# A change to a kernel

A Trainium2 kernel in raw Bass. Each change is traced through the code before it is run; then its result is given, and at the end why.

## The inputs

From the reference program:

~~~python
D_MODEL = 1024
BATCH = 1
SEQ = 1024
DEPTH = 1
POOL_WINDOWS = (2, 4, 8, 16)
POOL_GROUPS = len(POOL_WINDOWS)
POOL_WIDTH = D_MODEL
POOL_GROUP_DIM = POOL_WIDTH // POOL_GROUPS
SSM_EXPAND = 2
SSM_INNER = SSM_EXPAND * D_MODEL
SSM_HEAD_DIM = 64
SSM_HEADS = SSM_INNER // SSM_HEAD_DIM
SSM_GROUPS = 8
SSM_HEADS_PER_GROUP = SSM_HEADS // SSM_GROUPS
SSM_STATE = 128
SSM_CONV = 4
SSM_CHUNK = 128
SSM_CONV_DIM = SSM_INNER + 2 * SSM_GROUPS * SSM_STATE
SSM_NORM_GROUP = SSM_INNER // SSM_GROUPS
N_BRANCHES = 2
SPLITS = (
    POOL_WIDTH,
    POOL_WIDTH + SSM_INNER,
    POOL_WIDTH + SSM_INNER + SSM_CONV_DIM,
    POOL_WIDTH + SSM_INNER + SSM_CONV_DIM + SSM_HEADS,
    POOL_WIDTH + SSM_INNER + SSM_CONV_DIM + SSM_HEADS + D_MODEL,
)
IN_COLS = POOL_WIDTH + SSM_INNER + SSM_CONV_DIM + SSM_HEADS + N_BRANCHES * D_MODEL
PEER_HEADS = 8
PEER_KEYS = 128
PEER_EXPERTS = PEER_KEYS * PEER_KEYS
PEER_QUERY = 256
PEER_HALF = PEER_QUERY // 2
PEER_TOPK = 16
def setup_inputs(seed: int = 0) -> dict:
    key = jax.random.key(seed)
    ks = jax.random.split(key, 20)
    f32 = jnp.float32
    nrm = lambda k, shape, scale: jax.random.normal(k, shape, f32) * scale
    dt0 = jnp.exp(jax.random.uniform(ks[6], (DEPTH, SSM_HEADS), f32)
                  * (math.log(0.1) - math.log(0.001)) + math.log(0.001))
    return {
        "x": nrm(ks[0], (BATCH, SEQ, D_MODEL), 1.0),
        "w_in": nrm(ks[1], (DEPTH, D_MODEL, IN_COLS), D_MODEL ** -0.5),
        "pool_w": nrm(ks[2], (DEPTH, POOL_GROUPS, POOL_GROUP_DIM, POOL_GROUP_DIM), POOL_GROUP_DIM ** -0.5),
        "pool_scale": 1.0 + nrm(ks[3], (DEPTH, POOL_WIDTH), 0.02),
        "conv_w": nrm(ks[4], (DEPTH, SSM_CONV, SSM_CONV_DIM), SSM_CONV ** -0.5),
        "conv_b": nrm(ks[5], (DEPTH, SSM_CONV_DIM), 0.02),
        "dt_bias": dt0 + jnp.log(-jnp.expm1(-dt0)),
        "a_log": jnp.log(jax.random.uniform(ks[7], (DEPTH, SSM_HEADS), f32, 1.0, 16.0)),
        "d_skip": 1.0 + nrm(ks[8], (DEPTH, SSM_HEADS), 0.02),
        "ssm_norm_w": 1.0 + nrm(ks[9], (DEPTH, SSM_INNER), 0.02),
        "ssm_out": nrm(ks[10], (DEPTH, SSM_INNER, D_MODEL), SSM_INNER ** -0.5),
        "w_out": nrm(ks[11], (DEPTH, D_MODEL, D_MODEL), D_MODEL ** -0.5 * DN_BETA),
        "ln1_g": 1.0 + nrm(ks[12], (DEPTH, D_MODEL), 0.02),
        "ln1_b": nrm(ks[13], (DEPTH, D_MODEL), 0.02),
        "w_q": nrm(ks[14], (DEPTH, D_MODEL, PEER_HEADS * PEER_QUERY), D_MODEL ** -0.5),
        "sub_keys": nrm(ks[15], (DEPTH, 2, PEER_KEYS, PEER_HALF), PEER_HALF ** -0.5),
        "expert_u": nrm(ks[16], (DEPTH, PEER_EXPERTS, D_MODEL), D_MODEL ** -0.5),
        "expert_v": nrm(ks[17], (DEPTH, PEER_EXPERTS, D_MODEL), DN_BETA),
        "ln2_g": 1.0 + nrm(ks[18], (DEPTH, D_MODEL), 0.02),
        "ln2_b": nrm(ks[19], (DEPTH, D_MODEL), 0.02),
    }
def setup_inputs(seed=0):
    import zlib
    import numpy as np
    out = dict(_drawn_inputs(seed))
    spreads = {}
    factors = {'pool_scale': 3.237, 'd_skip': 3.517, 'ssm_norm_w': 2.791, 'ln2_g': 2.907, 'ln2_b': 2.842}
    for name, (base, spread) in spreads.items():
        noise = np.random.default_rng([zlib.crc32(name.encode()), seed]).standard_normal(out[name].shape)
        drawn = base * np.exp(spread * noise) if base else spread * noise
        out[name] = __import__('jax').numpy.asarray(drawn.astype(out[name].dtype))
    for name, factor in factors.items():
        out[name] = (out[name] * factor).astype(out[name].dtype)
    return out
~~~

## The kernel

This version passes the check below. Parts that the changes do not touch are left out, as marked.

~~~python
from contextlib import ExitStack
import concourse.bass as bass
from concourse import mybir
ALU = mybir.AluOpType
ACT = mybir.ActivationFunctionType
AX = mybir.AxisListType
F32 = mybir.dt.float32
U32 = mybir.dt.uint32
BF16 = mybir.dt.bfloat16
ds = bass.ds
P = 128
SEQ = 1024
D = 1024
KD = D // P
T = 256
NT = T // P
CHUNK = (1, 1, 2, 2, 2)
NC = len(CHUNK)
TILES = SEQ // P
FIRST = [sum(CHUNK[:c]) for c in range(NC + 1)]
WINDOWS = (2, 4, 8, 16)
HALO = 16
INNER = 2 * D
HEADS = 32
HD = 64
GROUPS = 8
HG = HEADS // GROUPS
GW = HG * HD
TAPS = 4
PH = 8
KEYS = 128
TOPK = 16
UNITS = NT * PH
CANDIDATES = ((1, 0, 0, 8), (1, 1, 0, 4), (0, 0, 2, 6), (0, 1, 2, 2),
              (1, 0, 8, 8), (1, 1, 4, 4), (0, 0, 8, 8), (0, 1, 4, 4), (1, 2, 2, 3), (0, 2, 3, 2), (1, 3, 3, 1))
FIRST_CAND = sum(n for _, _, _, n in CANDIDATES[:4])
NCAND = sum(n for _, _, _, n in CANDIDATES)
ALPHA = 2.0 ** 0.25
EPS = 1e-5
NEG = -1e30
LOWEST = -3.4028234663852886e38
RING = 4
AJ = 4
BA, BC, BW, BD = 8 * AJ, 12, 4, 8
BLOCKS = BA + BC + BW + BD
MA, MC, MW, MD = 12, 8, 4, 8
TA, TW, TD = 12, 4, 8
ROWS = 12
DIAGS = 8
LEAD = 28
PAIRED = 800
GROUP = 4
LEAD2 = 7
WIDE = 10
AHEAD = 5
TILE = PH * TOPK
PAIRS = TILES * TILE
WIDTHS = ((128, 28, 16, 42, 24), (40, 6, 6, 12, 12), (88, 16, 10, 34, 32), (124, 26, 16, 40, 38), (128, 28, 16, 42, 42))
EARLY = 24
BEGIN = [EARLY + sum(map(sum, WIDTHS[1:c])) - (0 if c else sum(WIDTHS[0])) for c in range(NC)]
END = EARLY + sum(map(sum, WIDTHS[1:]))
PA, PC, PW, PD = 32, 7, 16, 42
ATC = AJ * PA
ATW = ATC + 4 * PC
ATD = ATW + PW
EDGES = (0, ATC, ATW, ATD, ATD + PD, ATD + 2 * PD)
def step(c, off):
    stage = max(n for n in range(5) if EDGES[n] <= max(off, 0))
    length = EDGES[stage + 1] - EDGES[stage]
    return BEGIN[c] + sum(WIDTHS[c][:stage]) + (off - EDGES[stage]) * WIDTHS[c][stage] // length
def position(p):
    c = max(c for c in range(NC) if BEGIN[c] <= p)
    at = p - BEGIN[c]
    for stage, width in enumerate(WIDTHS[c]):
        if at < width:
            return c, EDGES[stage] + at * (EDGES[stage + 1] - EDGES[stage]) // width
        at -= width
def step_of_v(q):
    if q >= PAIRED:
        return q + LEAD2
    return min(q + LEAD, PAIRED)
DECAYS = (7, 8, 10, 11)
CONV = (0, 1, 3, 4)
FILL = 3
def made_main(c, m):
    if CHUNK[c] == NT:
        return True
    if m < AJ * MA:
        return m % MA not in DECAYS[2:]
    return not AJ * MA + MC + 2 <= m < AJ * MA + MC + 4
def made_turn(c, m):
    if m < AJ * TA:
        return not (c < FILL and m % TA in CONV or CHUNK[c] < NT and m % TA in (6, 9))
    return CHUNK[c] == NT or not AJ * TA + 2 <= m < AJ * TA + 4
def ordinals(made, n):
    table, total = [], 0
    for c in range(NC):
        table.append([])
        for m in range(n):
            table[c].append(total)
            total += made(c, m)
    return table + [[total]]
MAIN_AT = ordinals(made_main, AJ * MA + MC + MW + MD)
TURN_AT = ordinals(made_turn, AJ * TA + TW + TD)
def where(q):
    tile = q // TILE
    c = max(c for c in range(NC) if FIRST[c] <= tile)
    return c, tile - FIRST[c], q // TOPK - FIRST[c] * PH
def share_of_pe(p):
    if p >= END:
        return 0.6
    c, off = position(p)
    if off < ATC:
        return SHARES[c][0] if off % PA >= 19 else 0.0
    if off < ATW:
        return 0.0
    if off < ATD:
        return SHARES[c][1]
    return SHARES[c][2] if off < ATD + 30 else SHARES[c][3]
SHARES = ((0.0, 0.0, 0.0, 0.0), (0.0, 0.4, 0.75, 1.0), (0.0, 0.4, 0.75, 1.0), (0.4, 0.4, 0.75, 1.0), (0.4, 0.4, 0.75, 1.0))
def assign_rows():
    on_pe, due = [], 0.0
    for q in range(PAIRS):
# ... lines 124 to 128 left out
        elif edge:
            due = min(due, 1.0)
    order, count = [], {True: 0, False: 0}
    at = 0
# ... lines 133 to 146 left out
SETTLE = 6
def spans_of_bank():
    found = []
    for c in range(NC):
# ... lines 151 to 153 left out
        while p < end:
            stop = min(end, (p // TILE + 1) * TILE)
            if stop - p > SETTLE:
                found.append((c, first, p, stop))
# ... lines 158 to 160 left out
BANKED = spans_of_bank()
ON_PE, ORDER, BOTH = assign_rows()
PLACE = {(table, q): n for n, (table, q, _, _) in enumerate(ORDER)}
SCAN_ROWS, ZY_ROWS = 3, 2
GUESTS = SCAN_ROWS + ZY_ROWS
ENTER, LEAVE = 8, 4
def step_of(n):
    table, q, _, _ = ORDER[n]
    return step_of_v(q) if table else q
def guest_span(c, g):
    begin = step(c, ATW if g < SCAN_ROWS else ATD) + ENTER
    return max(begin, 0), BEGIN[c + 1] - LEAVE if c + 1 < NC else PAIRED + 1
def assign_buffers():
    used, place_of, before, entry = {}, [], [], {}
    for n in range(len(ORDER)):
        p = step_of(n)
        free = list(range(ROWS))
        for g in range(GUESTS):
            for c in range(NC):
                begin, end = guest_span(c, g)
                if begin <= p < end:
                    free.append(ROWS + g)
                    front = c
        b = min(free, key=lambda b: used[b][-1] if b in used else b - 1000)
        before.append(used[b][-1] if b in used else None)
        place_of.append((b, len(used.setdefault(b, []))))
        used[b].append(n)
# ... lines 188 to 190 left out
BUFFER_OF, BEFORE, ENTRY, USED = assign_buffers()
def guests_done(c, by_pe, first, last):
    spans = [range(*guest_span(c, g)) for g in range(GUESTS)]
    return max([ORDER[n][3] for g in range(first, last) for n in USED[ROWS + g]
                if step_of(n) in spans[g] and ORDER[n][2] == by_pe], default=0)
PE_ORDER = [q for q in range(PAIRS) if ON_PE[q]]
PE_NUMBER = {q: n for n, q in enumerate(PE_ORDER)}
def build(nc, x, xt, wblocks, wdt, poolw, pscale, convw, convb, dtb, alog, dskip, normw,
          ln1g, ln1b, ln2g, ln2b, subkt, eu, ev, euv, out):
    with ExitStack() as ctx:
        def sb(name, shape, dt=F32):
            return ctx.enter_context(nc.sbuf_tensor(name, shape, dt))
        def pb(name):
            return ctx.enter_context(nc.psum_tensor(name, [P, 512], F32))
        def sem(name):
            return ctx.enter_context(nc.semaphore(name))
        main = pb("main0"), pb("main1")
        turn = pb("turn0"), pb("turn1")
        hbank = ctx.enter_context(nc.psum_tensor("hbank", [P, D], F32))
# ... lines 210 to 214 left out
        wdt_s = sb("wdt_s", [P, KD, HEADS])
        subk = sb("subk", [P, 2, KEYS])
        lng2, lnb2 = sb("lng2", [P, D]), sb("lnb2", [P, D])
        cw = sb("cw", [P, AJ * 4 * 2, TAPS])
# ... lines 219 to 227 left out
        ident_short, mask_short = sb("ident_short", [P, P], BF16), sb("mask_short", [P, P], BF16)
        mask4 = mask_short[:, :].unsqueeze(1).to_broadcast([P, HG, P])
        iota = sb("iota", [P, NCAND])
        pfix = sb("pfix", [P, 4, 16])
# ... lines 232 to 242 left out
        BT, CT = sb("BT", [P, 2, T]), sb("CT", [P, 2, T])
# ... lines 244 to 260 left out
        NTH = NT * HEADS
# ... lines 262 to 268 left out
        late = sb("late", [P, INNER // P * T])
        yT = late[:, :].rearrange("p (k t) -> p k t", k=INNER // P)
        qT = late[:, 0:1024].rearrange("p (b s t) -> p b s t", b=2, s=2)
        ssb = late[:, 1024:2048].rearrange("p (b r n) -> p b r n", b=2, r=4)
        picked = late[:, 2048:2048 + TOPK * NCAND]
        snext = late[:, 3608:3608 + 2 * KEYS].rearrange("p (s n) -> p s n", s=2)
        bm = late[:, 2976:2976 + 128].rearrange("p (u k) -> p u k", u=8)
        posf = late[:, 3104:3104 + 128].rearrange("p (u k) -> p u k", u=8)
        self_ = late[:, 3232:3232 + 128].rearrange("p (u k) -> p u k", u=8)
        bex = late[:, 3360:3360 + 128].rearrange("p (u k) -> p u k", u=8)
        bsum = late[:, 3488:3488 + 8]
        cnext = late[:, 3496:3496 + 2 * NCAND].rearrange("p (s n) -> p s n", s=2)
        mflat = merged[:, :, :].rearrange("p k t -> p (k t)")
        tm = mflat[:, 0:256].rearrange("p (u s k) -> p u s k", u=8, s=2)
        tf = mflat[:, 256:512].rearrange("p (u s k) -> p u s k", u=8, s=2)
        chosen = mflat[:, 0:512].rearrange("p (x u s k) -> p x u s k", x=2, u=8, s=2)
        pairs = mflat[:, 512:512 + 16 * NCAND].rearrange("p (x u n) -> p x u n", x=2, u=8)
        cand, candi = pairs[:, 0, :, :], pairs[:, 1, :, :]
        tmi = sb("tmi", [P, 8, 2, TOPK], U32)
        pos = sb("pos", [P, 8, TOPK], U32)
        hb = [sb(f"hb{b}", [P, NT, D]) for b in range(2)]
        stats, mv = sb("stats", [P, NT, 2, 6]), sb("mv", [P, NT, 2])
        lstd = sb("lstd", [P, NT])
        lrst = sb("lrst", [P, NT])
        idx = [sb(f"idx{b}", [P, UNITS, TOPK], U32) for b in range(2)]
        gate = [sb(f"gate{b}", [P, UNITS, TOPK]) for b in range(2)]
        hdot, hgel, hact = (sb(n, [P, 2, TOPK]) for n in ("hdot", "hgel", "hact"))
# ... lines 296 to 303 left out
        BOTHS = len(both)
# ... lines 305 to 346 left out
        BANKS = 2
        TURNED = 10
        STATE = 1
        NCONST = 10
        def spread(ap, n):
            s = list(ap.shape)
            return ap.unsqueeze(len(s)).to_broadcast(s + [n])
        def heads(table, t, j, gg):
            return table[:, ds(t * HEADS + j * 2 * HG + gg * HG, HG)]
        def weave(slots, front, per_slot=1, after=0, rest=True):
            for n, _ in enumerate(slots):
                if n >= after:
                    for _ in range(per_slot):
                        next(front, None)
            if rest:
                for _ in front:
                    pass
        def mains(c, m):
            return MAIN_AT[c + m // len(MAIN_AT[0])][m % len(MAIN_AT[0])]
        def turns(c, m):
            return TURN_AT[c + m // len(TURN_AT[0])][m % len(TURN_AT[0])]
        def scans(c, j, s):
            return 2 * AJ * FIRST[c] + 2 * CHUNK[c] * j + s
        def emptied(eng, c, m):
            eng.wait_ge(main_free, mains(c, m) + BANKS)
        def unturned(eng, c, m):
            eng.wait_ge(turn_free, turns(c, m) + BANKS)
        def conv_tile(n):
            return (xs[:, 0:2, :], xs[:, 2:4, :], BT, CT)[n]
        def place(c, x):
            return lambda off: step(c, x + off)
        def row(table, q):
            if q >= PAIRED:
                n = q - PAIRED
                return both[n % BOTHS][:, table * D:(table + 1) * D], both_ready[n % BOTHS], (n // BOTHS + 1) * 16
            r, turns_ = BUFFER_OF[PLACE[table, q]]
            return rows[r], row_ready[r], (turns_ + 1) * 16
        def number(table, q):
            if q >= PAIRED:
                return BOTH[q - PAIRED][2]
            return ORDER[PLACE[table, q]][3]
        def groups_before(q):
            return q // TOPK if q < PAIRED else PAIRED // TOPK + (q - PAIRED) // GROUP
        def rows_of_pe(q):
            return sum(ON_PE[:q])
        block = ctx.enter_context(nc.Block())
        @block.sync
        def _(sp):
            def load_blocks(c, b):
                for r in range(RING):
                    sp.wait_ge(block_done, c * BLOCKS + b + r + 1)
                    sp.dma_start(ring[r][:, :, :], wblocks[ds(b + r, 1), :, :].rearrange("o p (k n) -> (o p) k n", k=KD)
                                 ).then_inc(w_ready[r], 16)
                    if c == 0 and b == 0 and r == 1:
                        load_constants()
            def load_constants():
                for dst_, src in ((wdt_s[:, :, :], wdt), (dtb_s[:, :], dtb.to_broadcast([P, HEADS])),
                                  (a_s[:, :], alog.to_broadcast([P, HEADS])), (cw[:, :, :], convw),
                                  (cbias[:, :], convb), (psc[:, :], pscale), (nw[:, :], normw),
                                  (dsk[:, :], dskip), (subk[:, :, :], subkt),
                                  (lng2[:, :], ln2g.to_broadcast([P, D]))):
                    sp.dma_start(dst_, src).then_inc(const_dma, 16)
            def load_xt(c):
                sp.dma_start(xT[:, :, 0:CHUNK[c] * P], xt[:, :, ds(FIRST[c] * P, CHUNK[c] * P)]).then_inc(xt_ready, 16)
            def superchunk(c):
                for j in range(AJ):
                    load_blocks(c, j * 8)
                    if j:
                        sp.wait_ge(turn_ready, turns(c, (j - 1) * TA + 3) + TURNED)
                    elif c:
                        sp.wait_ge(turn_ready, turns(c - 1, 3 * TA + 3) + TURNED)
                    sp.dma_start(pw[:, :, :], poolw[ds(j, 1), :, :, :].rearrange("o p k n -> (o p) k n")
                                 ).then_inc(pw_ready, 16)
                    load_blocks(c, j * 8 + 4)
                for m in range(2):
                    load_blocks(c, BA + m * 4)
                sp.wait_ge(turn_ready, turns(c, AJ * TA) + TURNED)
                sp.dma_start(xres[:, 0:CHUNK[c], :], x[ds(FIRST[c] * P, CHUNK[c] * P), :].rearrange("(t p) d -> p t d", p=P)).then_inc(xres_ready, 16)
                sp.dma_start(lng1, ln1g.to_broadcast([P, D])).then_inc(xres_ready, 16)
                sp.dma_start(lnb1, ln1b.to_broadcast([P, D])).then_inc(xres_ready, 16)
                for m in range(2):
                    load_blocks(c, BA + 8 + m * 4)
                sp.wait_ge(block_done, c * BLOCKS + BA + BC + RING)
            def rest(c):
                for m in range(2):
                    load_blocks(c, BA + 16 + m * 4)
            load_xt(0)
            for c in range(NC - 1):
                superchunk(c)
                load_xt(c + 1)
                rest(c)
            superchunk(NC - 1)
            rest(NC - 1)
        @block.gpsimd
        def _(pool):
            pool.memset(ones[:, :], 1.0).then_inc(const_made, 1)
            pool.memset(mask[:, :], 0.0).then_inc(const_made, 1)
            pool.wait_ge(const_dma, 16 * NCONST)
            pool.memset(ident[:, :], 0.0).then_inc(const_made, 1)
            pool.wait_ge(const_made, 3)
            pool.affine_select(out=ident[:, :], in_=ident[:, :], compare_op=ALU.not_equal, fill=1.0, base=0,
                               pattern=[[1, P]], channel_multiplier=-1).then_inc(const_made, 1)
            pool.affine_select(out=upper[:, :], in_=ones[:, :], compare_op=ALU.is_ge, fill=0.0, base=0,
                               pattern=[[1, P]], channel_multiplier=-1).then_inc(const_made, 1)
            pool.affine_select(out=mask[:, :], in_=mask[:, :], compare_op=ALU.is_ge, fill=NEG, base=0,
                               pattern=[[1, P]], channel_multiplier=-1).then_inc(const_made, 1)
            pool.iota(iota[:, :], pattern=[[1, NCAND]], base=0, channel_multiplier=0,
                      allow_small_or_imprecise_dtypes=True).then_inc(const_made, 1)
            for w in range(4):
                pool.iota(pfix[:, w, :], pattern=[[1, 16]], base=1, channel_multiplier=0,
                          allow_small_or_imprecise_dtypes=True).then_inc(const_made, 1)
            for n, (table, q, _, _) in enumerate(ORDER):
                (c, _, u), k = where(q), q % TOPK
                r, _ = BUFFER_OF[n]
                if table == 0 and k == 0 and u in (0, 4):
                    pool.wait_ge(idx_ready, c * 2 + u // 4 + 1)
                for front, guest in [ENTRY[n]] if n in ENTRY else []:
                    if guest < SCAN_ROWS:
                        pool.wait_ge(pair_merged, (front + 1) * 4)
                        pool.wait_ge(st_ready, 2 * AJ * (FIRST[front] + CHUNK[front]))
                    else:
                        pool.wait_ge(h_ready, FIRST[front] + CHUNK[front])
                if BEFORE[n] is not None:
                    _, _, by_pe, number_ = ORDER[BEFORE[n]]
                    pool.wait_ge(row_free_pe if by_pe else row_free, number_)
                pool.indirect_dma_start(rows[r], None, (eu, ev)[table],
                                        bass.IndirectOffsetOnAxis(ap=idx[c % 2][:, u, k:k + 1], axis=0)
                                        ).then_inc(row_ready[r], 16)
            for n, (q, _, _) in enumerate(BOTH):
                (c, _, u), k = where(q), q % TOPK
                r = n % BOTHS
                if n == 0:
                    pool.wait_ge(block_done, NC * BLOCKS + RING)
                    pool.wait_ge(idx_ready, NC * 2)
                if n == RING + 4:
                    pool.wait_ge(row_free, guests_done(NC - 1, False, SCAN_ROWS, GUESTS))
                    pool.wait_ge(row_free_pe, guests_done(NC - 1, True, SCAN_ROWS, GUESTS))
                if n == WIDE:
                    pool.wait_ge(row_free, sum(not by_pe for _, _, by_pe, _ in ORDER))
                    pool.wait_ge(row_free_pe, sum(by_pe for _, _, by_pe, _ in ORDER))
                if n >= BOTHS:
                    _, by_pe, number_ = BOTH[n - BOTHS]
                    pool.wait_ge(row_free_pe if by_pe else row_free, number_)
                pool.indirect_dma_start(both[r], None, euv,
                                        bass.IndirectOffsetOnAxis(ap=idx[c % 2][:, u, k:k + 1], axis=0)
                                        ).then_inc(both_ready[r], 16)
        @block.tensor
        def _(pe):
            def block_in(c, turns, n):
                pe.wait_ge(w_ready[n % RING], (c * (BLOCKS // RING) + turns + n // RING + 1) * 16)
                return ring[n % RING]
            def bank(c, m, n):
                pe.wait_ge(main_free, mains(c, m + n) + 1)
                return main[mains(c, m + n) % BANKS]
            def turn_bank(c, m, n):
                pe.wait_ge(turn_free, turns(c, m + n) + 1)
                return turn[turns(c, m + n) % BANKS]
            def channels(c, dst_, w, src):
                tc = CHUNK[c] * P
                for ct in range(2):
                    for k in range(KD):
                        last = pe.matmul(dst_[:, ct * tc:(ct + 1) * tc], w[:, k, ct * P:(ct + 1) * P], src[:, k, 0:tc],
                                         start=(k == 0), stop=(k == KD - 1))
                return last
            def tokens(c, dst_, w, src):
                for t in range(CHUNK[c]):
                    for k in range(KD):
                        last = pe.matmul(dst_[:, t * 256:(t + 1) * 256], src[:, k, t * P:(t + 1) * P], w[:, k, :],
                                         start=(k == 0), stop=(k == KD - 1))
                return last
            def dt_product(c):
                pe.wait_ge(xt_ready, (c + 1) * 16)
                pe.wait_ge(st_used, scans(c, 0, 0) + STATE)
                for t in range(CHUNK[c]):
                    for k in range(KD):
                        last = pe.matmul(stbank[:, 256 + t * HEADS:256 + (t + 1) * HEADS], xT[:, k, t * P:(t + 1) * P],
                                         wdt_s[:, k, :], start=(k == 0), stop=(k == KD - 1))
                last.then_inc(dt_proj, 1)
            def dt_sums(c):
                pe.wait_ge(adt_ready, c + 1)
                nth = CHUNK[c] * HEADS
                pe.matmul(stbank[:, 320:320 + nth], upper[:, :], adt[:, 0:nth], start=True, stop=True)
                pe.matmul(stbank[:, 384:384 + nth], ones[:, :], adt[:, 0:nth], start=True, stop=True).then_inc(acum_ready, 1)
            def scan_scores(c, j, s):
                t, gg = s // 2, s % 2
                lbank = bank(c, j * MA, DECAYS[s])
                pe.matmul(lbank[:, :], ident_short[:, :], mask4, start=True, stop=False,
                          skip_group_check=True)
                for h in range(HG):
                    last = pe.matmul(lbank[:, h * P:(h + 1) * P],
                                     adtc[:, t, gg * HG + h:gg * HG + h + 1].to_broadcast([P, P]), upper[:, :],
                                     start=False, stop=(h == HG - 1), skip_group_check=True)
                last.then_inc(l_ready, 1)
# ... lines 540 to 561 left out
            def convolve(c, j, n):
                pe.wait_ge(conv_raw, (c - FILL) * 4 * AJ + j * 4 + n + 1)
                dst_ = turn_bank(c, j * TA, CONV[n])
                tc = CHUNK[c] * P
                for ct in range(2):
                    for k in range(TAPS):
                        last = pe.matmul(dst_[:, ct * tc:(ct + 1) * tc], cdiag[:, ct, k, :], craw[:, n % 2, ct, k:k + tc],
                                         start=(k == 0), stop=(k == TAPS - 1))
                last.then_inc(turn_ready, 1)
# ... lines 571 to 584 left out
            def until(p):
                nonlocal at
                while at < PAIRS and step_of_v(at) < p:
                    if ON_PE[at]:
                        sum_row(at)
                    at += 1
# ... lines 591 to 651 left out
            def front_a3(c, j):
                until(step(c, (j + 1) * PA + 3))
                pe.wait_ge(yn_ready, c * AJ + j + 1)
                for gg in range(2):
                    dst_ = turn_bank(c, j * TA, 10 + gg)
                    for ct in range(2):
                        for t in range(CHUNK[c]):
                            last = pe.transpose(dst_[:, (ct * CHUNK[c] + t) * P:(ct * CHUNK[c] + t + 1) * P],
                                                yg[:, t, gg * GW + ct * P:gg * GW + (ct + 1) * P], ident[:, :])
                    last.then_inc(turn_ready, 1)
# ... lines 662 to 709 left out
                def query(i, hh):
                    w = block_in(c, (BA + BC + BW) // RING + i, hh)
                    dst_ = bank(c, AJ * MA + MC + MW + i * 4, hh)
                    channels(c, dst_, w, hT).then_inc(block_done, 1)
                def score(i, hh):
                    emptied(pe, c, AJ * MA + MC + MW + i * 4 + hh + 1)
                    dst_ = turn_bank(c, AJ * TA + TW + i * 4, hh)
                    for t in range(CHUNK[c]):
                        for side in range(2):
                            n = t * 2 + side
                            last = pe.matmul(dst_[:, n * KEYS:(n + 1) * KEYS], qT[:, hh % 2, side, t * P:(t + 1) * P],
                                             subk[:, side, :], start=True, stop=True)
                    last.then_inc(turn_ready, 1)
# ... lines 723 to 787 left out
        def _(act):
            def filled(c, blocks, m):
                act.wait_ge(block_done, c * BLOCKS + blocks + RING)
                return main[mains(c, m) % BANKS]
            def turned(c, m, n):
                act.wait_ge(turn_ready, turns(c, m + n) + 1 + TURNED)
                return turn[turns(c, m + n) % BANKS]
# ... lines 795 to 809 left out
            def conv_weights(c, j, n):
                if c < FILL:
                    return
                for ct in range(2):
                    for k in range(TAPS):
                        last = act.activation(cdiag[:, ct, k, :], ident[:, :], ACT.Copy,
                                              scale=cw[:, ds(j * 8 + n * 2 + ct, 1), k:k + 1].rearrange("p a b -> p (a b)"))
                last.then_inc(conv_raw, 1)
# ... lines 818 to 859 left out
            def gelu(q, n):
                b, k = q // TOPK % 2, q % TOPK
                if q >= PAIRED:
                    act.wait_ge(dot_done, q + n - PAIRED)
                else:
                    act.wait_ge(row_free, number(0, q + n - 1))
                act.activation(hgel[:, b, k:k + n], hdot[:, b, k:k + n], ACT.Gelu).then_inc(gelu_ready, 1)
            def diagonal(q):
                n, g = PE_NUMBER[q], q // TOPK
                act.wait_ge(hact_ready, groups_before(q) + 1)
                if n >= DIAGS:
                    act.wait_ge(row_free_pe, n - DIAGS + 1)
                act.activation(vdiag[:, n % DIAGS, :], ident[:, :], ACT.Copy,
                               scale=hact[:, g % 2, q % TOPK:q % TOPK + 1]).then_inc(vdiag_ready, 1)
            def tile_std(t):
                act.wait_ge(ln2_var, t + 1)
                act.activation(pstd[:, :], pstd[:, :], ACT.Sqrt).then_inc(ln2_std, 1)
            def tile_out(t):
                act.wait_ge(out_ready, t + 1)
                act.dma_start(out[ds(t * P, P), :], acc[t % 2][:, :]).then_inc(out_done, 16)
# ... lines 880 to 939 left out
            def silu_z(c, j, g):
                nt = CHUNK[c]
                src = filled(c, j * 8 + 7 + g, j * MA + 6 + 3 * g)[:, 0:nt * GW].rearrange("p (t n) -> p t n", t=nt)
                act.activation(zs[:, 0:nt, g * GW:(g + 1) * GW], src, ACT.Silu).then_inc(main_free, 1)
# ... lines 944 to 973 left out
            def decays(c, j, s):
                n = scans(c, j, s)
                act.wait_ge(l_ready, n + 1)
                act.wait_ge(m_done, n + 1)
                t, gg = s // 2, s % 2
                lbank = main[mains(c, j * MA + DECAYS[s]) % BANKS]
                for h in range(HG):
                    last = act.activation(lexp[:, s % 2, h, :], lbank[:, h * P:(h + 1) * P], ACT.Exp,
                                          bias=nacum[:, ds(t * HEADS + j * 2 * HG + gg * HG + h, 1)])
                last.then_inc(main_free, 1)
# ... lines 984 to 1004 left out
            def turned_y(c, j):
                tc = CHUNK[c] * P
                for gg in range(2):
                    src = turned(c, j * TA, 10 + gg)
                    for ct in range(2):
                        k = j * 4 + gg * 2 + ct
                        last = act.activation(yT[:, ds(k, 1), 0:tc], src[:, ct * tc:(ct + 1) * tc].unsqueeze(1), ACT.Copy,
                                              scale=nw[:, ds(k, 1)])
                    last.then_inc(turn_free, 1)
# ... lines 1014 to 1044 left out
            def front_d(c):
                def query(i, hh):
                    tc = CHUNK[c] * P
                    src = filled(c, BA + BC + BW + i * 4 + hh + 1, AJ * MA + MC + MW + i * 4 + hh
                                 )[:, 0:2 * tc].rearrange("p (a t) -> p a t", a=2)
                    act.copy(qT[:, hh % 2, :, 0:tc], src).then_inc(main_free, 1)
                def score(i, hh):
                    n = 2 * CHUNK[c]
                    src = turned(c, AJ * TA + TW + i * 4, hh)[:, 0:n * KEYS].rearrange("p (a n) -> p a n", a=n)
                    act.wait_ge(topk_done, c * PH + i * 4 + hh + 1)
                    act.copy(ssb[:, hh % 2, 0:n, :], src).then_inc(turn_free, 1)
                def exps(i):
                    act.wait_ge(sm_in, c * 2 + i + 1)
                    all_ = bex[:, 0:4 * CHUNK[c], :]
                    act.activation(all_, all_, ACT.Exp).then_inc(sm_exp, 1)
# ... lines 1060 to 1103 left out
                exps(1)
            act.dma_start(lnb2[:, :], ln2b.to_broadcast([P, D])).then_inc(out_done, 16)
            act.sem_inc(main_free, BANKS)
            act.sem_inc(turn_free, BANKS)
# ... lines 1108 to 1122 left out
        def _(dve):
            def front_dt(c):
# ... lines 1125 to 1133 left out
                dve.drain()
                dve.tensor_tensor(e, v, u, ALU.min).then_inc(dt_abs, 1)
                yield
                dve.wait_ge(dt_exp, c + 1)
                dve.tensor_scalar(u, e, 1.0, None, ALU.add).then_inc(dt_u, 1)
                dve.drain()
                dve.tensor_scalar(dt, u, -1.0, None, ALU.add)
# ... lines 1141 to 1152 left out
                dve.tensor_tensor(ad.rearrange("p (t h) -> p t h", t=nt), dt.rearrange("p (t h) -> p t h", t=nt),
                                  a_s[:, :].unsqueeze(1).to_broadcast([P, nt, HEADS]), ALU.mult).then_inc(adt_ready, 1)
                yield
                dve.wait_ge(acum_ready, c + 1)
                dve.tensor_scalar(na, stbank[:, 320:320 + nth], -1.0, None, ALU.mult)
                dve.drain()
                dve.tensor_tensor(de, stbank[:, 384:384 + nth], na, ALU.add).then_inc(dec_in, 1)
                yield
                dve.wait_ge(dec_ready, c + 1)
                dve.tensor_tensor(de, de, dt, ALU.mult)
                dve.drain()
            def pooling(c, j, first):
# ... lines 1165 to 1168 left out
                E = HALO + tc
                src, dst_, reach = praw, psa, 1
                for w in range(j + 1):
                    lo = 2 * reach - 1
                    dve.tensor_tensor(dst_[:, :, lo:E], src[:, :, lo:E], src[:, :, lo - reach:E - reach], ALU.add)
                    dve.drain()
                    if w < j:
# ... lines 1176 to 1178 left out
                if first:
                    start = 16
                    fixed = yt1[:, 0:32].rearrange("p (a t) -> p a t", a=2)
                    dve.tensor_tensor(fixed, dst_[:, :, HALO:HALO + 16],
                                      pfix[:, j, :].unsqueeze(1).to_broadcast([P, 2, 16]), ALU.mult)
                    dve.drain()
                    dve.scalar_tensor_tensor(out=pooled[:, :, 0:16], in0=fixed, scalar=1.0 / WINDOWS[j],
                                             in1=praw[:, :, HALO:HALO + 16], op0=ALU.mult, op1=ALU.subtract)
                dve.scalar_tensor_tensor(out=pooled[:, :, start:tc], in0=dst_[:, :, HALO + start:E], scalar=1.0 / WINDOWS[j],
                                         in1=praw[:, :, HALO + start:E], op0=ALU.mult, op1=ALU.subtract
                                         ).then_inc(pool_done, 1)
                dve.drain()
                yield
            def convolution(c, j, n):
# ... lines 1193 to 1195 left out
                for k in range(TAPS - 1):
                    for ct in range(2):
                        w = cw[:, ds(j * 8 + n * 2 + ct, 1), k:k + 1].rearrange("p a b -> p (a b)")
                        last = dve.scalar_tensor_tensor(out=dst_[:, ct, :], in0=craw[:, n % 2, ct, k:k + tc], scalar=w,
                                                        in1=dst_[:, ct, :], op0=ALU.mult, op1=ALU.add)
                    if k < TAPS - 2:
                        dve.drain()
                last.then_inc(conv_sum, 1)
                yield
            def merge_pool(c, j):
                unturned(dve, c, j * TA + 3)
                tc = CHUNK[c] * P
                dve.tensor_tensor(merged[:, ds(j * 2, 2), 0:tc], asb[:, :, 0:tc], gps[:, :, 0:tc], ALU.mult)
                for t in range(CHUNK[c]):
                    last = dve.tensor_copy(adtc[:, t, :], adt[:, ds(t * HEADS + j * 2 * HG, 2 * HG)])
                last.then_inc(adtc_ready, 1)
                yield
            def scan_pre(c, j, s):
# ... lines 1214 to 1222 left out
                dve.tensor_tensor(mm[:, s % 2, :, :], lexp[:, s % 2, :, :],
                                  cbs[:, s, :].unsqueeze(1).to_broadcast([P, HG, P]), ALU.mult).then_inc(m_done, 1)
                yield
            def scan_post(c, j, s):
# ... lines 1227 to 1236 left out
                dve.drain()
                dve.tensor_tensor(yt1[:, :], yt1[:, :], ybank[:, 0:GW], ALU.add).then_inc(y_free, 1)
                dve.wait_ge(st_ready, n + 1)
                dve.tensor_tensor(st, st, stbank[:, 0:GW], ALU.add).then_inc(st_used, 1)
                yield
                dve.drain()
# ... lines 1243 to 1247 left out
            def rms_scale(c, j):
                steps = 2 * CHUNK[c]
                yield
                dve.wait_ge(rms_sqrt, c * AJ + j + 1)
                dve.reciprocal(rmsr[:, 0:steps], rms[:, 0:steps]).then_inc(rms_rstd, 1)
                yield
            def scan(c, j):
                unturned(dve, c, j * TA + 8)
                yield from scan_pre(c, j, 0)
                steps = 2 * CHUNK[c]
                for s in range(steps):
                    if s < steps - 1:
                        yield from scan_pre(c, j, s + 1)
                    yield from scan_post(c, j, s)
                yield from rms_scale(c, j)
            def front_pair(c, q):
                tc = CHUNK[c] * P
                g, m = (a[:, q % 2, :, :].rearrange("p a b -> p (a b)")[:, 0:2 * tc].rearrange("p (a t) -> p a t", a=2)
                        for a in (lexp, mm))
                dst_ = merged[:, 2 * q:2 * q + 2, 0:tc]
                emptied(dve, c, AJ * MA + 2 * q + 2)
                dve.tensor_tensor(m, m, g, ALU.mult)
                dve.drain()
                dve.tensor_tensor(dst_, dst_, m, ALU.add).then_inc(pair_merged, 1)
                yield
            def front_w(c):
                for t in range(CHUNK[c]):
# ... lines 1275 to 1277 left out
                    h = hb[c % 2][:, t, :]
                    dve.scalar_tensor_tensor(out=h, in0=xres[:, t, :], scalar=ALPHA, in1=h, op0=ALU.mult, op1=ALU.add)
                    dve.drain()
                    yield
# ... lines 1282 to 1285 left out
                    dve.drain()
                    dve.tensor_scalar(lstd[:, t:t + 1], mv[:, t, 1:2], EPS, None, ALU.add).then_inc(ln1_var, 1)
                    yield
                    dve.wait_ge(ln1_std, FIRST[c] + t + 1)
                    dve.reciprocal(lrst[:, t:t + 1], lstd[:, t:t + 1])
                    dve.drain()
                    dve.scalar_tensor_tensor(out=h, in0=h, scalar=mv[:, t, 0:1], in1=lng1, op0=ALU.subtract, op1=ALU.mult)
                    dve.drain()
                    yield
                    dve.scalar_tensor_tensor(out=h, in0=h, scalar=lrst[:, t:t + 1], in1=lnb1, op0=ALU.mult, op1=ALU.add
                                             ).then_inc(h_ready, 1)
                    if t == CHUNK[c] - 1:
# ... lines 1298 to 1311 left out
                        dve.match_replace(snext[:, side, :], tm[:, u, side, 0:8], s[side], LOWEST)
                    dve.drain()
                    yield
                    for side in range(2):
                        dve.max(tm[:, u, side, 8:16], snext[:, side, :])
                    dve.drain()
                    for side in range(2):
                        last = dve.max_index(tmi[:, u, side, 8:16], tm[:, u, side, 8:16], snext[:, side, :])
                    yield
                last.then_inc(topk_done, 1)
            def candidates(c):
                n_u = 4 * CHUNK[c]
                dve.drain()
                dve.tensor_copy(tf[:, 0:n_u, :, :], tmi[:, 0:n_u, :, :])
                dve.drain()
                dve.tensor_scalar(tf[:, 0:n_u, 0, :], tf[:, 0:n_u, 0, :], float(KEYS), None, ALU.mult)
                dve.drain()
                src, dst_ = chosen[:, :, 0:n_u, :, :], pairs[:, :, 0:n_u, :]
                at = 0
                for along, fixed, lo, n in CANDIDATES:
                    other = src[:, :, :, 1 - along, fixed:fixed + 1].to_broadcast([P, 2, n_u, n])
                    dve.tensor_tensor(dst_[:, :, :, at:at + n], src[:, :, :, along, lo:lo + n], other, ALU.add)
                    at += n
                    if at == FIRST_CAND:
                        yield
                dve.drain()
                yield
                for u in range(0, n_u, 2):
                    for a in range(2):
                        dve.max(bm[:, u + a, 0:8], cand[:, u + a, :])
                    dve.drain()
                    for a in range(2):
                        dve.max_index(pos[:, u + a, 0:8], bm[:, u + a, 0:8], cand[:, u + a, :])
                        dve.match_replace(cnext[:, a, :], bm[:, u + a, 0:8], cand[:, u + a, :], LOWEST)
                    dve.drain()
                    for a in range(2):
                        dve.max(bm[:, u + a, 8:16], cnext[:, a, :])
                    dve.drain()
                    for a in range(2):
                        dve.max_index(pos[:, u + a, 8:16], bm[:, u + a, 8:16], cnext[:, a, :])
                    yield
                dve.drain()
                dve.tensor_copy(posf[:, 0:n_u, :], pos[:, 0:n_u, :])
                dve.tensor_tensor(bex[:, 0:n_u, :], bm[:, 0:n_u, :], bm[:, 0:n_u, 0:1].to_broadcast([P, n_u, TOPK]),
                                  ALU.subtract).then_inc(sm_in, 1)
                dve.drain()
                yield
            def pick(u, units, k, n):
                shape = [P, units, 8, n]
                wide = picked[:, 0:units * 8 * n].rearrange("p (u k n) -> p u k n", u=units, k=8)
                number_ = iota[:, 0:n].unsqueeze(1).unsqueeze(1).to_broadcast(shape)
                at_ = posf[:, u:u + units, k:k + 8].unsqueeze(3).to_broadcast(shape)
                expert = candi[:, u:u + units, 0:n].unsqueeze(2).to_broadcast(shape)
                dve.tensor_tensor(wide, number_, at_, ALU.is_equal)
                dve.drain()
                dve.tensor_tensor(wide, wide, expert, ALU.mult)
                dve.drain()
                dve.tensor_reduce(self_[:, u:u + units, k:k + 8], wide, AX.X, ALU.add)
                dve.drain()
            def choose(c, i):
                nt = CHUNK[c]
                n_u = 4 * nt
                for u in range(0, n_u, 4):
                    pick(u, 4, 0, FIRST_CAND)
                    yield
                    for a in range(u, u + 4, 2):
                        pick(a, 2, 8, NCAND)
                        yield
                dve.wait_ge(sm_exp, c * 2 + i + 1)
                sums = bsum[:, 0:n_u]
                dve.tensor_reduce(sums, bex[:, 0:n_u, :], AX.X, ALU.add)
                dve.drain()
                dve.reciprocal(sums, sums)
                dve.drain()
                for t in range(nt):
                    to = ds(t * PH + i * 4, 4)
                    last = dve.tensor_copy(idx[c % 2][:, to, :], self_[:, t:n_u:nt, :])
                    dve.tensor_tensor(gate[c % 2][:, to, :], bex[:, t:n_u:nt, :],
                                      spread(sums.rearrange("p (h t) -> p h t", t=nt)[:, :, t], TOPK), ALU.mult)
                last.then_inc(idx_ready, 1)
                dve.drain()
                yield
            def front_d(c, i):
                for hh in range(4):
                    yield from side_topk(c, i, hh)
                yield from candidates(c)
                yield from choose(c, i)
            def dot(p):
                g, k = divmod(p, TOPK)
                c, t, _ = where(p)
                r, ready, landed = row(0, p)
                dve.wait_ge(ready, landed)
                h = hb[c % 2][:, t, :]
                for n, (_, _, first, stop) in enumerate(BANKED):
                    if p == first:
                        dve.wait_ge(h_banked, n + 1)
                    if first <= p < stop:
                        h = hbank[:, :]
                last = dve.tensor_tensor_reduce(r, r, h, 1.0, 0.0, ALU.mult, ALU.add, hdot[:, g % 2, k:k + 1])
                last.then_inc(dot_done if p >= PAIRED else row_free, 1)
            def weights(q, n):
                g, k = divmod(q, TOPK)
                b = g % 2
                c, _, u = where(q)
                dve.wait_ge(gelu_ready, groups_before(q) + 1)
                dve.tensor_tensor(hact[:, b:b + 1, k:k + n], hgel[:, b:b + 1, k:k + n],
                                  gate[c % 2][:, ds(u, 1), k:k + n], ALU.mult).then_inc(hact_ready, 1)
            summed = weighed = 0
            def sum_row(q):
# ... lines 1421 to 1430 left out
                dve.scalar_tensor_tensor(out=a, in0=r, scalar=hact[:, g % 2, k:k + 1],
                                         in1=a, op0=ALU.mult, op1=ALU.add).then_inc(row_free, 1)
                summed = number(1, q)
            def start_tile(t):
                c, at, _ = where(t * TILE)
                h = hb[c % 2][:, at, :]
                dve.wait_ge(out_done, max(t, 1) * 16)
                dve.tensor_scalar(acc[t % 2][:, :], h, ALPHA, None, ALU.mult)
                dve.drain()
            def finish_tile(t):
# ... lines 1441 to 1443 left out
                for half in range(2):
                    o = a[:, half * 512:(half + 1) * 512]
                    last = dve.tensor_tensor(o, o, vbank[half][:, :], ALU.add)
                last.then_inc(vsum_read, 1)
                yield
# ... lines 1449 to 1453 left out
                dve.drain()
                dve.tensor_scalar(pstd[:, :], pmv[:, 1:2], EPS, None, ALU.add).then_inc(ln2_var, 1)
                yield
                yield
# ... lines 1458 to 1460 left out
                dve.drain()
                dve.scalar_tensor_tensor(out=a, in0=a, scalar=pmv[:, 0:1], in1=lng2[:, :], op0=ALU.subtract, op1=ALU.mult)
                yield
                dve.drain()
                dve.scalar_tensor_tensor(out=a, in0=a, scalar=prst[:, :], in1=lnb2[:, :], op0=ALU.mult, op1=ALU.add
                                         ).then_inc(out_ready, 1)
                yield
            finishing = iter(())
            def pair(p):
# ... lines 1470 to 1485 left out
                if p == PAIRED:
                    dot(p)
                next(finishing, None)
                if due and due % TILE == 0 and step_of_v(due - 1) == p:
                    finishing = finish_tile(due // TILE - 1)
            due = 0
            at = step(0, 0)
            def until(p):
                nonlocal at
                for o in range(at, p):
                    pair(o)
                at = max(at, p)
            def weave(p, front, steps):
                nonlocal at
                start, done = at, 0
                for o in range(start, p):
                    pair(o)
                    while done * (p - start) < (o + 1 - start) * steps:
                        next(front, None)
                        done += 1
                at = max(at, p)
                for _ in front:
                    pass
# ... lines 1509 to 1520 left out
            for w in range(4):
                dve.tensor_scalar(pfix[:, w, :], pfix[:, w, :], float(WINDOWS[w]), None, ALU.min)
            dve.drain()
            dve.reciprocal(pfix[:, :, :], pfix[:, :, :])
            dve.drain()
            for w in range(4):
                dve.tensor_scalar(pfix[:, w, :], pfix[:, w, :], float(WINDOWS[w]), None, ALU.mult)
            dve.wait_ge(const_dma, 16 * NCONST)
            dve.wait_ge(a_made, 1)
            dve.tensor_scalar(a_s[:, :], a_s[:, :], -1.0, None, ALU.mult).then_inc(dve_ready, 1)
            dve.drain()
            for c in range(NC):
# ... lines 1533 to 1567 left out
_OUT = (1, SEQ, D)
def kernel(**inputs):
# ... lines 1570 to 1576 left out
    def blk(w, col):
        return w[:, col:col + 256].reshape(KD, P, 256).transpose(1, 0, 2).reshape(P, KD * 256)
# ... lines 1579 to 1588 left out
    def by_block(v):
        v = v.reshape(-1, 4096)
        cols = []
        for j in range(AJ):
            for c0 in (512 * j, 512 * j + 256, INNER + 256 * j, INNER + D + 256 * j):
                cols += [v[:, c0:c0 + P], v[:, c0 + P:c0 + 2 * P]]
        return np.stack(cols, 0).transpose(2, 0, 1)
# ... lines 1596 to 1615 left out
    args = [nc.dram_tensor(k, v.shape, mybir.dt.from_np(v.dtype), kind="ExternalInput").ap() for k, v in arrays.items()]
    args.append(nc.dram_tensor("h_out", (SEQ, D), F32, kind="ExternalOutput").ap())
# ... lines 1618 to 1621 left out
~~~

## The check

Each version is built for the chip and then run in the instruction-level simulator with its race detector on. The run must end, and the outputs must be finite and agree with the reference within bounds. A version can fail by a data race, a semaphore race, a deadlock, NaN or inf, wrong values, a read of memory that it has not written, or a refusal by the build. The simulator fills memory that was never written with NaN and refuses most reads of bytes that still belong to an earlier tile. The race detector takes semaphore waits and drains, with what follows from them, as order. Queue order serves between TensorE's matmuls and transposes, except in the row-tile case below; on another engine it does not order a compute instruction's write after an earlier compute instruction's read, whatever the distance. It also counts as data races, when nothing orders them, two engines on one PSUM bank and 32-partition quadrant, reads included; two matmuls from different row tiles of one tiling mode into one bank and quadrant; and two Pool instructions in which different Q7 cores both read or both write the same 16 partitions, the cores being counted from each operand's start partition. A wait on an engine's compute instruction covers its earlier compute instructions. Most reads of SBUF or PSUM bytes last written under another tensor's name are refused, padding included.

## Change 1, to the kernel above

~~~diff
--- before.py
+++ after.py
@@ -5,6 +5,7 @@
 ACT = mybir.ActivationFunctionType
 AX = mybir.AxisListType
 F32 = mybir.dt.float32
+I32 = mybir.dt.int32
 U32 = mybir.dt.uint32
 BF16 = mybir.dt.bfloat16
 ds = bass.ds
@@ -35,6 +36,7 @@
               (1, 0, 8, 8), (1, 1, 4, 4), (0, 0, 8, 8), (0, 1, 4, 4), (1, 2, 2, 3), (0, 2, 3, 2), (1, 3, 3, 1))
 FIRST_CAND = sum(n for _, _, _, n in CANDIDATES[:4])
 NCAND = sum(n for _, _, _, n in CANDIDATES)
+EXPERTS = KEYS * KEYS
 ALPHA = 2.0 ** 0.25
 EPS = 1e-5
 NEG = -1e30
@@ -450,7 +452,7 @@
                                pattern=[[1, P]], channel_multiplier=-1).then_inc(const_made, 1)
             pool.affine_select(out=mask[:, :], in_=mask[:, :], compare_op=ALU.is_ge, fill=NEG, base=0,
                                pattern=[[1, P]], channel_multiplier=-1).then_inc(const_made, 1)
-            pool.iota(iota[:, :], pattern=[[1, NCAND]], base=0, channel_multiplier=0,
+            pool.iota(iota[:, :], pattern=[[EXPERTS, NCAND]], base=0, channel_multiplier=0,
                       allow_small_or_imprecise_dtypes=True).then_inc(const_made, 1)
             for w in range(4):
                 pool.iota(pfix[:, w, :], pattern=[[1, 16]], base=1, channel_multiplier=0,
@@ -1351,22 +1353,22 @@
                         dve.max_index(pos[:, u + a, 8:16], bm[:, u + a, 8:16], cnext[:, a, :])
                     yield
                 dve.drain()
-                dve.tensor_copy(posf[:, 0:n_u, :], pos[:, 0:n_u, :])
+                dve.tensor_scalar(posf[:, 0:n_u, :], pos[:, 0:n_u, :], float(EXPERTS), None, ALU.mult)
+                dve.tensor_tensor(candi[:, 0:n_u, :], candi[:, 0:n_u, :], iota[:, :].unsqueeze(1).to_broadcast([P, n_u, NCAND]),
+                                  ALU.add)
                 dve.tensor_tensor(bex[:, 0:n_u, :], bm[:, 0:n_u, :], bm[:, 0:n_u, 0:1].to_broadcast([P, n_u, TOPK]),
                                   ALU.subtract).then_inc(sm_in, 1)
                 dve.drain()
                 yield
             def pick(u, units, k, n):
                 shape = [P, units, 8, n]
-                wide = picked[:, 0:units * 8 * n].rearrange("p (u k n) -> p u k n", u=units, k=8)
-                number_ = iota[:, 0:n].unsqueeze(1).unsqueeze(1).to_broadcast(shape)
+                apart = picked[:, 0:units * 8 * n]
                 at_ = posf[:, u:u + units, k:k + 8].unsqueeze(3).to_broadcast(shape)
                 expert = candi[:, u:u + units, 0:n].unsqueeze(2).to_broadcast(shape)
-                dve.tensor_tensor(wide, number_, at_, ALU.is_equal)
-                dve.drain()
-                dve.tensor_tensor(wide, wide, expert, ALU.mult)
-                dve.drain()
-                dve.tensor_reduce(self_[:, u:u + units, k:k + 8], wide, AX.X, ALU.add)
+                dve.tensor_tensor(apart.bitcast(I32).rearrange("p (u k n) -> p u k n", u=units, k=8), expert, at_, ALU.subtract)
+                dve.drain()
+                dve.tensor_reduce(self_[:, u:u + units, k:k + 8],
+                                  apart.bitcast(U32).rearrange("p (u k n) -> p u k n", u=units, k=8), AX.X, ALU.min)
                 dve.drain()
             def choose(c, i):
                 nt = CHUNK[c]
~~~

### Trace

1. The diff, hunk by hunk.
 - `I32` and `EXPERTS = KEYS * KEYS` = 16384 are new names.
 - The Pool `iota` over `[P, NCAND]` steps by 16384 instead of 1.
 - `candidates`: `posf` becomes `pos` times 16384 (it was a copy). A new in-place add puts `iota` onto `candi`, which lies in `merged`.
 - `pick`: the is_equal, multiply and add-reduce become one subtract written as int32 into `picked` (in `late`), then a min-reduce that reads those words as uint32 into `self_`. One op and one drain go. No semaphore, allocation or wait changes.

2. Constants. `CANDIDATES[:4]` holds 8+4+6+2 = 20, so `FIRST_CAND` = 20. The rest add 8+4+8+4+3+2+1 = 30, so `NCAND` = 50. The iota values are 0, 16384, ..., 49*16384 = 802816. All are below 2^24 and exact in fp32. The step 16384 and count 50 also fit signed 16 bits. The output is still fp32 in SBUF from Pool, with `allow_small_or_imprecise_dtypes` kept and the same `.then_inc(const_made, 1)`.

3. Who writes `iota` before the new read? Pool does, ahead of the four `pfix` iotas. The vector engine's startup reads `pfix`, which is later on the Pool queue, before the loop over c. The wait in front of it is in the left-out lines 1509 to 1520. The first `candidates(0)` comes after that startup and after waits on products of the whole front, and the old `pick` needed the same order. The move from `pick` to `candidates` crosses no startup point. In the printed lines no other consumer of `iota` remains that would want step 1.

4. Does `candi` hold a whole number in 0..16383 before the add? `tf` receives `tmi` (0..127), and `tf[..., 0, :]` is multiplied by 128 after a drain. The pair loop adds the two sides for x=1: at most 127*128+127 = 16383. `pairs` is rewritten in each `candidates(c)` call, and `front_d(c, i)` makes that call for each i, so the offset cannot accumulate. After the add, entry n holds e_n + 16384n, with maximum 819199, still exact.

5. Is the in-place add ordered? The writers of `pairs` are followed by `dve.drain()` and `yield`. The u loop reads only `cand`, the x=0 part (400 columns), while `candi` is the next 400. The `dve.drain()` before the `posf` write stands ahead of the add. The add reads and writes the same addresses elementwise. The next instruction writes `bex` from `bm`, with no overlap. The later `dve.drain()` closes the add before `pick`. For CHUNK 1, n_u = 4: rows 0..3 are written, added to and read. For CHUNK 2, n_u = 8 likewise. `iota[:, :].unsqueeze(1).to_broadcast([P, n_u, NCAND])` matches `[P, n_u, 50]`.

6. Could the waits around `merged` be too weak for one more access? The add touches bytes that the same engine has just written with the pair additions, between those and the picks. The other engines' accesses to `merged` had to be ordered against that whole interval already. The add precedes the `sm_in` increment, but ACT's use of `sm_in` in `exps` concerns only `bex`.

7. `posf` is now a `tensor_scalar` on a uint32 input with an fp32 output. The Trainium skill's Vector engine page says that compute is fp32 and integer operands are converted, exactly below 2^24. `pos` is at most 49, so the product is at most 802816. The prior reads of `posf` by `pick` ended with a drain. The readers follow the drain after `bex`.

8. The subtraction by hand: in0 = `expert`, in1 = `at_`, giving e_n + 16384(n − pos). With pos = 3:
 - n = 3 gives e_3 in 0..16383.
 - n = 4 gives at least 16384.
 - n = 2 gives −16384..−1.
 - n = 0 gives −49152..−32769.
 Magnitudes stay under 2^24, so the int32 output is exact. At pos = 0 nothing is negative. At pos = 49, the last slot, only n = 49 is non-negative.

9. Does the uint32 reading order these correctly? −1 is 0xFFFFFFFF and −16384 is 0xFFFFC000. Both convert to about 4.29e9, and rounding there still leaves them far above 16383. The most negative value, −802816, also maps near 4.294e9. The non-negative words keep their values. The minimum is therefore e_pos, and it is exact whether the compare is done in fp32 or in integers. The fp32 output `self_` receives it, then `idx` gets the whole number through the unchanged `tensor_copy`.

10. Suspicion: for k 0..7 only 20 candidates are searched. Could pos be 20 or more, where the old code returned 0 and the new one returns a word near 4.29e9, an out-of-bounds gather? The r-th best sum of two sorted lists can be taken at ranks (i, j) with i*j ≤ r. The pairs with i*j ≤ 8 number 8+4+2+2+1+1+1+1 = 20. The first four entries give (1, 1..8), (2, 1..4), (3..8, 1) and (3..4, 2): precisely those 20. So slots 0..7 lie in 0..19, barring rounding ties, for which the former zero was wrong too. For k 8..15 all 50 are scanned, and `max_index` yields 0..49.

11. Shapes and bounds. `pick(u, 4, 0, 20)` uses 4*8*20 = 640 columns. `pick(a, 2, 8, 50)` uses 800. `picked` spans 2048..2847 of `late` and `bm` starts at 2976. The bitcast keeps 4-byte elements, so rearranging `(u k n)` is valid both times. Each operand has a partition dim and three free dims, as before. in0 is in `merged`, in1 and the output in `late`, all at start partition 0, so no quadrant mismatch arises. Both views are of `late`, so the bytes stay under one tensor's name.

12. Write and read of `picked`: the subtract is followed by `dve.drain()`, then the reduce, then `dve.drain()`. Successive picks are separated by that last drain. The removed drain stood between two ops that no longer exist separately. The reduction is along X, with a min to an fp32 output, so no low-precision sum is involved. All of it is SBUF on the vector engine.

13. Could negative int32 words, which are NaN patterns as fp32, be read later? The printed readers of columns 2048..2847 are the uint32 reduce and `yT` of the next chunk. `turned_y` rewrites `yT` over `0:tc` for each k, and `channels` and `tokens` read sources only up to the chunk's tc. The `yT` consumer itself is in left-out lines. `ssb` (1024..2047), `snext` (3608..) and `cnext` (3496..) lie elsewhere. As int32 output the words are finite. `yT` is overwritten before use on the printed evidence.

14. Weighing: ordering, ranges, broadcast shapes and exactness all close, and no fault was met. The riskiest new access is the uint32 min-reduce of int32 words. It is closed by `dve.drain()` between the two, and by every wrong candidate reading as at least 16384. A small doubt remains over the builder's acceptance of the bitcast views with mixed dtypes. The forecast is a pass.

Verdict before the run: it passes the check (chance of passing: 88 in 100).

### Result

The version passed the check. It also gave the right result on a Trainium2 chip.

## Why change 1 passed

A near version failed with a data race:

~~~text
RaceCondition: Single-core race (core 0)
READ(late) without proper synchronization with prior op WRITE(late) which is DVE instruction #332, but this READ is only synchronized with DVE instructions through #331.
Prior Instruction I-22131 : DVE TensorCopy out=[dt.float32@late_set+3104:[[4096, 128], [1, 64]]] in=[dt.uint32@pos_set:[[128, 128], [1, 64]]] 
[cut]
~~~

From that version to this one:

~~~diff
--- before.py
+++ after.py
@@ -1354,10 +1354,9 @@
                     yield
                 dve.drain()
-                dve.tensor_copy(posf[:, 0:n_u, :], pos[:, 0:n_u, :])
+                dve.tensor_scalar(posf[:, 0:n_u, :], pos[:, 0:n_u, :], float(EXPERTS), None, ALU.mult)
                 dve.tensor_tensor(candi[:, 0:n_u, :], candi[:, 0:n_u, :], iota[:, :].unsqueeze(1).to_broadcast([P, n_u, NCAND]),
                                   ALU.add)
                 dve.tensor_tensor(bex[:, 0:n_u, :], bm[:, 0:n_u, :], bm[:, 0:n_u, 0:1].to_broadcast([P, n_u, TOPK]),
                                   ALU.subtract).then_inc(sm_in, 1)
-                dve.tensor_scalar(posf[:, 0:n_u, :], posf[:, 0:n_u, :], float(EXPERTS), None, ALU.mult)
                 dve.drain()
                 yield
~~~

The easiest place to break was the stretch in `candidates` that now prepares `posf` and `candi`. `posf` is written by one `tensor_scalar` that reads `pos` directly. The `candi` add and the `bex` subtraction do not touch `posf`, and the `dve.drain()` before the `yield` completes the write before `pick` reads it.

The near version wrote `posf` with a `tensor_copy`, then scaled it in place after `bex` with no drain between. The message names the prior write: a TensorCopy from `pos` to `late` at 3104, which is `posf`, DVE instruction #332. The read was synchronized only through #331. The reader is cut off, but is the in-place scaling by the code. Intervening Vector instructions did not order the pair for the checker. The deciding rule, waits and drains as order, comes from the check and the message; the Vector engine page says that the automatic DRAIN does not make a same-engine read after write safe, but names one intervening Vector op among the cures.

The values hold too. `expert - at_` is in 0..16383 only for the matching candidate. A later candidate gives at least 16384, and an earlier one is negative and reads as a huge uint32, so `ALU.min` returns the wanted expert. Magnitudes stay at or below 819199, under 2^24. The `dve.drain()` between subtraction and reduction orders `picked`.

The trace in hindsight. The forecast was right. Steps 8 and 9 decided the values, and steps 5, 7 and 12 the order: step 7 ties the `posf` readers to the drain after `bex`, though it does not single out the missing in-place read that sank the near version. The pass settles the doubt in step 14 over the mixed-dtype bitcast views, and the right chip result supports reading negative int32 words as large uint32 values. Step 3 on the startup wait and step 13 on the `yT` consumer rested partly on left-out lines.

To carry over. When a conversion and a scaling on VectorE are folded into one instruction or split in two, check that no undrained read of the intermediate remains. When a masked sum becomes an unsigned minimum, check the matching, later and earlier candidates' ranges and their exactness.
